# A change to a kernel

A Trainium2 kernel in raw Bass. Each change is traced through the code before it is run; then its result is given, and at the end why.

## The inputs

From the reference program:

~~~python
D_MODEL = 1024
BATCH = 1
SEQ = 256
DEPTH = 1
MEM_LEN = 256
NORM_EPS = 1e-6
SSD_HEAD_DIM = 64
SSD_HEADS = D_MODEL // SSD_HEAD_DIM
SSD_INNER = SSD_HEADS * SSD_HEAD_DIM
SSD_GROUPS = 4
SSD_HEADS_PER_GROUP = SSD_HEADS // SSD_GROUPS
SSD_STATE = 128
SSD_CONV = 4
SSD_CHUNK = 128
SSD_CONV_CH = SSD_INNER + 2 * SSD_GROUPS * SSD_STATE
FOX_HEAD_DIM = 128
FOX_HEADS = D_MODEL // FOX_HEAD_DIM
FOX_INNER = FOX_HEADS * FOX_HEAD_DIM
Q_BLOCK = 128
N_BRANCH = 2
IN_SPLITS = (SSD_INNER, SSD_CONV_CH, SSD_HEADS, FOX_INNER, FOX_INNER, FOX_INNER, FOX_HEADS, N_BRANCH * D_MODEL)
IN_COLS = sum(IN_SPLITS)
X_HEADS = 4
X_HEAD_DIM = D_MODEL // X_HEADS
N_EXPERTS = 32
TOP_K = 4
D_EXPERT = D_MODEL
SWIGLU_ALPHA = 1.702
SWIGLU_LIMIT = 7.0
EXPERT_BLOCK = 128
kernel_name = 'hybrid_ssd_fox_moe_layer'
~~~

The reference program's inputs, by name, type and shape:

~~~text
x: float32 [1, 256, 1024]
mem: float32 [1, 256, 1024]
norm_mix_g: float32 [1, 1024]
w_in: float32 [1, 1024, 8216]
conv_w: float32 [1, 4, 2048]
conv_b: float32 [1, 2048]
dt_bias: float32 [1, 16]
a_log: float32 [1, 16]
d_skip: float32 [1, 16]
ssd_norm_g: float32 [1, 1024]
w_ssd_branch: float32 [1, 1024, 1024]
b_forget: float32 [1, 8]
w_fox_branch: float32 [1, 1024, 1024]
b_gates: float32 [1, 2, 1024]
w_out: float32 [1, 1024, 1024]
norm_cross_g: float32 [1, 1024]
norm_mem_g: float32 [1, 1024]
w_cross_q: float32 [1, 1024, 1024]
w_cross_kv: float32 [1, 1024, 2048]
w_cross_o: float32 [1, 1024, 1024]
norm_ffn_g: float32 [1, 1024]
w_router: float32 [1, 1024, 32]
b_router: float32 [1, 32]
w_expert_in: float32 [1, 32, 1024, 2048]
b_expert_in: float32 [1, 32, 2048]
w_expert_out: float32 [1, 32, 1024, 1024]
b_expert_out: float32 [1, 32, 1024]
norm_final_g: float32 [1024]
~~~

## The kernel

This version passes the check below. Parts that the changes do not touch are left out, as marked.

~~~python
from contextlib import ExitStack
import numpy as np
import concourse.bass as bass
from concourse import mybir
D = 1024
S = 256
P = 128
KT = D // P
TB = S // P
SSD_H, SSD_P = 16, 64
SSD_G = 4
FOX_H = 8
X_H, X_D = 4, 256
NE, TOPK = 32, 4
DE = 1024
SLOTS = 64
MAX_EXTRA = S // SLOTS - 1
MAX_ITEMS = NE + TOPK * S // SLOTS
NI = 64
# ... lines 20 to 22 left out
NO_SLOT = 4096.0
MASKED = -1e30
FOX_SCALE = 128 ** -0.5
X_SCALE = X_D ** -0.5
C_Z, C_XBC, C_DT, C_Q, C_K, C_V, C_F, C_G = 0, 1024, 3072, 3088, 4112, 5136, 6160, 6168
def layer_program(nc, x, mem, norm_mix_g, w_in, conv_w, conv_b, dt_bias, a_log, d_skip, ssd_norm_g,
# ... lines 29 to 33 left out
    AX = mybir.AxisListType
# ... lines 35 to 53 left out
    NU = len(units)
    ON_ACT = {"xbc", "z", "q", "gate", "cq"}
    BY_TOKEN = {"v", "cv"}
    def unit(name, n):
        return next(u for u, (a, b, _) in enumerate(units) if (a, b) == (name, n))
    def drained(u):
        act = units[u][0] in ON_ACT
        return act, sum((units[v][0] in ON_ACT) == act for v in range(u + 1))
# ... lines 62 to 66 left out
    with ExitStack() as ctx:
        def sb(name, shape, dt=f32):
            return ctx.enter_context(nc.sbuf_tensor(name, shape, dt))
        def sem(name):
            return ctx.enter_context(nc.semaphore(name))
        PAGE = 2048
# ... lines 73 to 76 left out
        def tiles(ap, n):
            return ap.rearrange("p (c t) -> p c t", c=n)
# ... lines 79 to 106 left out
        A_, B_, C_ = splits["A"], splits["B"], splits["C"]
        muT = tiles(page(20), KT)
        sq = tiles(page(21), KT)
        xtok = tiles(page(21), TB)
        uT = tiles(page(22), KT)
        hT = tiles(page(23), KT)
        def w_at(at, n):
            return page(12, n, at)
        xgs, xgT, glu, sig, lin, actT, ys = (w_at(512 * j, 512) for j in range(7))
        b2 = w_at(1024, 1024)
        sgT, sg = w_at(3584, 256), w_at(3840, 256)
        b1 = page(22)
        outsb = tiles(page(1), TB)
        late = sb("late", [P, PAGE])
        fmask = late[:, 0:384]
        c_g = late[:, 384:512]
        acT = late[0:24, 512:768]
# ... lines 124 to 129 stand in the diff
        ident = sb("ident", [P, P])
        tri = sb("tri", [P, 384])
        c_d = sb("c_d", [P, P])
        c_s = sb("c_s", [P, P])
# ... lines 134 to 148 stand in the diff
        mx = sb("mx", [P, 2, 2])
        rsum = sb("rsum", [P, 2, 2])
# ... lines 151 to 156 stand in the diff
        def table(n, rows=P):
            at = [next(table_at) for _ in range(n)][0]
            return page(20, 64 * n, at)[0:rows, :]
        def by_block(ap):
            return ap.rearrange("p (b n) -> p b n", b=TB)
        lg, em, msk, gt, posm = (by_block(table(1)) for _ in range(5))
        v8 = sb("v8", [P, TB, 8])
# ... lines 164 to 170 stand in the diff
        igate = by_block(table(2))
        sel, selb = table(2), table(1)
        meta = sb("meta", [1, NI + 1], i32)
        ps = ctx.enter_context(nc.psum_tensor("ps", [P, 8, 512], f32))
        CW, CB, G_MIX, G_CROSS, G_MEM, G_FFN, G_SSD, B_GATE = 0, 64, 80, 88, 96, 104, 112, 120
        ld_x, ld_mem, ld_prm, ld_small = sem("ld_x"), sem("ld_mem"), sem("ld_prm"), sem("ld_small")
        w_loaded = [sem("w_loaded0"), sem("w_loaded1")]
        w_hi_ready, w_lo_ready = sem("w_hi_ready"), sem("w_lo_ready")
        w_done = sem("w_done")
        a_hi_ready, a_lo_ready = sem("a_hi_ready"), sem("a_lo_ready")
        act_drained, dve_drained = sem("act_drained"), sem("dve_drained")
        consts, ld_skip, dsk_ready = sem("consts"), sem("ld_skip"), sem("dsk_ready")
        pool_chain, dve_chain, act_chain = sem("pool_chain"), sem("dve_chain"), sem("act_chain")
        prm_psum, prm_ready = sem("prm_psum"), sem("prm_ready")
        tr_psum, tr_copied, tr_squared = sem("tr_psum"), sem("tr_copied"), sem("tr_squared")
        squared = sem("squared")
        ms_psum, ms_root, st_ready, ms_rows, normed, normed_tiles = (sem("ms_psum"), sem("ms_root"), sem("st_ready"),
                                                       sem("ms_rows"), sem("normed"), sem("normed_tiles"))
# ... lines 189 to 200 left out
                                                  sem("f_rinv"), sem("f_norm"))
        pt_psum, pt_copied, fo_psum, yf_hi, yf_lo = (sem("pt_psum"), sem("pt_copied"), sem("fo_psum"),
                                                     sem("yf_hi"), sem("yf_lo"))
        gate_sig = sem("gate_sig")
        x_psum, x_max, x_exp, x_rinv, x_norm = (sem("x_psum"), sem("x_max"), sem("x_exp"),
                                                sem("x_rinv"), sem("x_norm"))
# ... lines 207 to 212 stand in the diff
            sem("cnt_psum"), sem("extra_ready"), sem("off_psum"), sem("posm_ready"),
            sem("ptr_psum"), sem("ptr_ready"))
        table_ready, item_psum, item_ready, meta_ready = (
            sem("table_ready"), sem("item_psum"), sem("item_ready"), sem("meta_ready"))
        ld_b = sem("ld_b")
        ld_g = sem("ld_g")
# ... lines 219 to 224 left out
        xg_psum, xg_copied, xgt_psum, xgt_ready = (sem("xg_psum"), sem("xg_copied"),
                                                   sem("xgt_psum"), sem("xgt_ready"))
        sgt_psum, sgt_ready, at_psum, at_ready = (sem("sgt_psum"), sem("sgt_ready"),
                                                  sem("at_psum"), sem("at_ready"))
        y_psum, y_ready = sem("y_psum"), sem("y_ready")
# ... lines 230 to 242 left out
        def _(sp_):
# ... lines 244 to 274 left out
            sp_.wait_ge(w_done, 2 * unit("cq", 3) + 2)
# ... lines 276 to 278 left out
            for u in range(unit("cv", 3), unit("co", 2)):
                load(u)
            sp_.wait_ge(xo_psum, X_H)
            load(unit("co", 2))
            chunk(0, 6)
            load(unit("co", 3))
            chunk(0, 7)
            for s in (1, 2):
                chunk(1, s)
            sp_.wait_ge(w_done, 2 * NU)
# ... lines 289 to 295 stand in the diff
                    sp_.wait_ge(e_used, 12 * i + (s + 2))
                    sp_.dma_start(e_slot(s, outside), e_chunk(i + 2, s)).then_inc((x_loaded if outside else e_loaded)[s], 16)
            def last_chunks(i):
                for s in range(XN, 12):
                    sp_.wait_ge(e_used, 12 * i + (s + 2))
                    sp_.dma_start(e_slot(s), e_chunk(i + 1, s)).then_inc(e_loaded[s], 16)
            with sp_.Fori(0, EARLY) as pair:
                first_chunks(2 * pair, False)
                last_chunks(2 * pair)
                first_chunks(2 * pair + 1, True)
# ... lines 306 to 312 left out
            sp_.wait_ge(e_used, 12 * (NE - 1) + 2)
            sp_.dma_start(gfin, norm_final_g.partition_broadcast(P)).then_inc(ld_g, 16)
# ... lines 315 to 327 left out
        def _(pool):
            done = [0]
            def link(ins):
                done[0] += 1
                ins.then_inc(pool_chain, 1)
                pool.wait_ge(pool_chain, done[0])
            nc.gpsimd.memset(ident[:, :], 0.0).then_inc(pool_chain, 1)
            nc.gpsimd.memset(tri[:, :], 1.0).then_inc(pool_chain, 1)
            nc.gpsimd.memset(fmask[:, :], 0.0).then_inc(pool_chain, 1)
            done[0] = 3
            pool.wait_ge(pool_chain, 3)
            nc.gpsimd.affine_select(out=ident[:, :], in_=ident[:, :], compare_op=ALU.not_equal, fill=1.0,
                                    base=0, pattern=[[-1, P]], channel_multiplier=1).then_inc(consts, 1)
            nc.gpsimd.memset(c_d[:, :], 1.0 / D).then_inc(consts, 1)
            nc.gpsimd.memset(eps[:, :], EPS).then_inc(consts, 1)
            for at in (0, 256):
                nc.gpsimd.affine_select(out=tri[:, at:at + P], in_=tri[:, at:at + P], compare_op=ALU.is_ge,
                                        fill=0.0, base=0, pattern=[[1, P]], channel_multiplier=-1).then_inc(consts, 1)
                nc.gpsimd.affine_select(out=fmask[:, at:at + P], in_=fmask[:, at:at + P], compare_op=ALU.is_ge,
                                        fill=MASKED, base=0, pattern=[[-1, P]], channel_multiplier=1).then_inc(consts, 1)
            nc.gpsimd.memset(c_g[:, :], 1.0 / 256).then_inc(consts, 1)
            nc.gpsimd.memset(c_s[:, :], -float(SLOTS)).then_inc(consts, 1)
            link(nc.gpsimd.iota(iotai[:, :, :], pattern=[[0, 2], [1, NI]], base=0, channel_multiplier=0))
            nc.gpsimd.tensor_copy(iota[:, :, :], iotai[:, :, :]).then_inc(consts, 1)
# ... lines 352 to 357 stand in the diff
            pool.dma_start(bdf[:, 16:24], b_forget[0].partition_broadcast(P)).then_inc(ld_small, 16)
            pool.dma_start(alog[:, :], a_log[0].partition_broadcast(P)).then_inc(ld_small, 16)
            pool.dma_start(brt[:, :], b_router[0].partition_broadcast(P)).then_inc(ld_small, 16)
# ... lines 361 to 371 stand in the diff
                nc.gpsimd.tensor_tensor(dm[h % 3], dm[h % 3], cbm[:, h // 4, :], ALU.mult).then_inc(s_mt, 1)
            for h in range(FOX_H):
                pool.wait_ge(f_rinv, h + 1)
                nc.gpsimd.tensor_scalar(ft[h % 2][:, 0:P], ft[h % 2][:, 0:P], rinv[:, h % 2, 0:1], None, ALU.mult).then_inc(f_norm, 1)
                nc.gpsimd.tensor_scalar(ft[h % 2][:, P:384], ft[h % 2][:, P:384], rinv[:, h % 2, 1:2], None, ALU.mult).then_inc(f_norm, 1)
            for h in range(X_H):
                pool.wait_ge(x_rinv, h + 1)
# ... lines 379 to 384 stand in the diff
            idn = ident[:, :]
            def transposes(src, n):
                for j in range(4):
                    if n:
                        pe.wait_ge(tr_copied, 4 * (n - 1) + j + 1)
                    for c in (2 * j, 2 * j + 1):
                        for tb in range(TB):
                            at = (c % 2) * S + tb * P
                            last = nc.tensor.transpose(ps[:, 4 + j, at:at + P], src[:, tb, c * P:(c + 1) * P], idn)
                    last.then_inc(tr_psum, 1)
            def mean_squares(squares, count):
                for tb in range(TB):
                    for c in range(KT):
                        if tb == 0 and c % 2 == 0:
                            pe.wait_ge(squares, count + c // 2 + 1)
                        last = mm(ps[:, 3, 508 + tb:509 + tb], sq[:, c, tb * P:(tb + 1) * P], c_d[:, 0:1],
                                  start=(c == 0), stop=(c == KT - 1))
                last.then_inc(ms_psum, 1)
            def inverse_rows(n):
                pe.wait_ge(st_ready, n + 1)
                for tb in range(TB):
                    last = mm(ps[:, 3, tb * P:(tb + 1) * P], st[:, tb:tb + 1].to_broadcast([P, P]), idn,
                              start=True, stop=True)
                last.then_inc(ms_rows, 1)
            def project(name, n, act, ready=None):
# ... lines 410 to 535 left out
            for g in range(SSD_G):
                for tb in range(TB):
                    at = (g % 2) * S + tb * P
# ... lines 539 to 579 left out
            for h in range(X_H + 1):
# ... lines 581 to 592 left out
                if h >= 1:
                    pe.wait_ge(x_norm, 2 * h)
                    for m in range(TB):
                        for b in range(TB):
                            at = m * S + b * P
# ... lines 598 to 600 left out
                if h < X_H:
                    project("cv", h, B_)
                if h >= 1:
                    pe.wait_ge(dve_drained, drained(unit("cv", y))[1])
                    pe.wait_ge(xpt_copied, y + 1)
                    if y >= 2:
                        pe.wait_ge(ox_lo, y - 1)
                    for j in range(2):
                        for m in range(TB):
                            last = mm(ps[:, 4 + y % 2, j * S:(j + 1) * S],
# ... lines 611 to 664 stand in the diff
            def gather(i1):
                pe.wait_ge(sel_ready, 2 * i1)
                for tb in range(TB):
                    for half in range(2):
                        last = mm(ps[64 * half:64 * (half + 1), 2, :], sel[:, 64 * tb:64 * (tb + 1)],
                                  xtok[:, tb, 512 * half:512 * (half + 1)], start=(tb == 0), stop=(tb == TB - 1))
                last.then_inc(xg_psum, 1)
            def gathered_transposes(i1):
                pe.wait_ge(xg_copied, i1)
                for m in range(4):
                    last = nc.tensor.transpose(ps[:, 2, m * P:(m + 1) * P], xgs[:, m * P:(m + 1) * P], idn)
                last.then_inc(xgt_psum, 1)
            def scatter(each=None):
                for tb in range(TB):
                    for half in range(2):
                        rows = slice(64 * half, 64 * (half + 1))
                        last = mm(ps[:, 4 + 2 * tb + half, :], sgT[rows, tb * P:(tb + 1) * P], ys[rows, :],
                                  start=False, stop=bool(each), skip_group_check=True)
# ... lines 683 to 691 stand in the diff
                pe.wait_ge(xgt_ready, i + 1)
                for s in range(8):
                    if s < XN:
                        pe.wait_ge((x_loaded if outside else e_loaded)[s], loads)
                    else:
                        pe.wait_ge(e_loaded[s], 16 * i + 16)
                    for b in range(2):
                        for half in range(2):
                            last = mm(ps[64 * half:64 * (half + 1), b, :], xg_cols[:, s % 4, s // 4, :],
                                      e_slot(s, outside)[:, b * DE + 512 * half:b * DE + 512 * (half + 1)],
# ... lines 702 to 742 left out
        def _(act):
            A = nc.scalar.activation
            done = [0]
            def link(ins):
                done[0] += 1
                ins.then_inc(act_chain, 1)
                act.wait_ge(act_chain, done[0])
# ... lines 750 to 772 left out
            def step(name, n):
                u = unit(name, n)
                split_weights(u + 1)
                if name not in ON_ACT:
                    return
                act.wait_ge(w_done, 2 * u + 2)
                bank = ps[:, u % PJ, :]
                two = bank.rearrange("p (a b) -> p a b", a=2)
                if name == "xbc":
                    ins = A(xb[:, 2 * n:2 * n + 2, 4:4 + S], two, ACT.Copy)
                elif name == "z":
                    ins = A(zs[:, 2 * n:2 * n + 2, :], two, ACT.Silu)
                elif name == "q":
                    ins = A(qT[:, 2 * n:2 * n + 2, :], two, ACT.Copy, scale=FOX_SCALE)
                elif name == "cq":
                    ins = A(qx[:, 2 * n:2 * n + 2, :], two, ACT.Copy, scale=X_SCALE)
                else:
                    for j in range(2):
                        c = 2 * n + j
                        ins = A(gate[:, c, :], bank[:, j * S:(j + 1) * S], ACT.Identity,
                                bias=prm[:, B_GATE + c:B_GATE + c + 1])
                ins.then_inc(act_drained, 1)
# ... lines 795 to 837 left out
            for h in range(1, FOX_H + 1):
# ... lines 839 to 854 left out
                A(C_[0][:, y, :], ps[:, 5, 0:S], ACT.Copy).then_inc(yf_hi, 1)
            act.wait_ge(act_drained, drained(unit("gate", 7))[1])
            A(gate[:, :, :], gate[:, :, :], ACT.Sigmoid).then_inc(gate_sig, 1)
            for n in range(4):
                step("ssd", n)
            act.wait_ge(w_done, 2 * unit("ssd", 3) + 2)
            for n in range(4):
                step("fox", n)
                act.wait_ge(merge_made, n + 1)
                A(A_[0][:, 2 * n:2 * n + 2, :], merged[:, 2 * n:2 * n + 2, :], ACT.Copy).then_inc(a_hi_ready, 1)
            split_act("mu", muT, B_, normed, 2, 0)
# ... lines 866 to 876 stand in the diff
            split_act("u2", uT, C_, normed_tiles, 4, 1)
            step("ck", 3)
            for n in range(4):
                step("cq", n)
            for h in range(X_H + 1):
                y = h - 1
                if h < X_H:
# ... lines 884 to 886 left out
                    for b in range(TB):
                        A(xp[h % 2][:, S * b:S * (b + 1)], ps[:, 6 + h % 2, S * b:S * (b + 1)], ACT.Exp,
                          bias=mx[:, h % 2, b:b + 1], accum_out=rsum[:, h % 2, b:b + 1]).then_inc(x_exp, 1)
                if h >= 1:
                    act.wait_ge(xpt_psum, y + 1)
                    if y >= 1:
                        act.wait_ge(xo_psum, y)
                    A(xPT, ps[:, 3, :], ACT.Copy).then_inc(xpt_copied, 1)
                if h < X_H:
                    step("cv", h)
# ... lines 897 to 915 stand in the diff
            gathered_copy(1)
            act.wait_ge(meta_ready, 1)
            n_items = act.value_load(meta[0:1, NI:NI + 1], min_val=NE, max_val=MAX_ITEMS)
            with act.Fori(0, n_items) as i:
                act.wait_ge(glu_ready, i + 1)
                A(sig, glu, ACT.Sigmoid, scale=ALPHA).then_inc(sig_ready, 1)
                gathered_copy(i + 2)
                act.wait_ge(sgt_psum, i + 1)
                A(sgT, ps[:, 3, 0:S], ACT.Copy).then_inc(sgt_ready, 1)
                act.wait_ge(at_psum, i + 1)
                A(actT, ps[:, 0, :], ACT.Copy).then_inc(at_ready, 1)
                act.wait_ge(y_psum, i + 1)
                A(ys, ps[:, 3, :], ACT.Copy).then_inc(y_ready, 1)
            for tb in range(TB):
                act.wait_ge(acc_done, tb + 1)
                A(outsb[:, tb, :], ps[:, 4 + 2 * tb:6 + 2 * tb, :].rearrange("p a b -> p (a b)"), ACT.Square,
                  accum_out=smal[:, tb, 2:3]).then_inc(f_sq, 1)
# ... lines 933 to 935 left out
        def _(dve):
            V_ = nc.vector
            done = [0]
            def link(ins):
                done[0] += 1
                ins.then_inc(dve_chain, 1)
                dve.wait_ge(dve_chain, done[0])
# ... lines 943 to 945 left out
            def split_act(name, src, dst, j):
                dve.wait_ge(a_hi_ready, SPLIT[name] + j + 1)
                pair = slice(2 * j, 2 * j + 2)
                V_.tensor_tensor(dst[1][:, pair, :], src[:, pair, :], dst[0][:, pair, :].bitcast(f32),
                                 ALU.subtract).then_inc(a_lo_ready, 1)
            def apply_norm(n, src, dst, gain, name=None, pair=None):
                dve.wait_ge(ms_rows, n + 1)
                for c in range(KT):
                    ins = V_.scalar_tensor_tensor(out=dst[:, c, :], in0=src[:, c, :],
                                                  scalar=prm[:, gain + c:gain + c + 1], in1=ps[:, 3, 0:S],
                                                  op0=ALU.mult, op1=ALU.mult)
                    if name and c % 2 == 1 and c < KT - 1:
                        ins.then_inc(normed_tiles, 1)
                        if c >= 3:
                            split_act(name, dst, pair, c // 2 - 1)
                ins.then_inc(normed, 1)
                if name:
                    dve.wait_ge(normed, n + 1)
                    V_.engine_nop().then_inc(normed_tiles, 1)
                    split_act(name, dst, pair, 2)
                    split_act(name, dst, pair, 3)
# ... lines 967 to 978 left out
            def step(name, n):
                u = unit(name, n)
                split_weights(u + 1)
                if name in ON_ACT:
                    return
                dve.wait_ge(w_done, 2 * u + 2)
                bank = ps[:, u % PJ, :]
                two = bank.rearrange("p (a b) -> p a b", a=2)
                pair = slice(2 * n, 2 * n + 2)
                if name == "k":
                    ins = V_.tensor_copy(kT[:, pair, :], two)
                elif name == "ck":
                    ins = V_.tensor_copy(kxT[:, pair, :], two)
                elif name == "v":
                    ins = V_.tensor_copy(V[:, :, 256 * n:256 * (n + 1)], two)
                elif name == "cv":
                    ins = V_.tensor_copy(Vx[:, :, 256 * n:256 * (n + 1)], two)
                elif name == "ssd":
                    ins = V_.tensor_tensor(merged[:, pair, :], two, gate[:, pair, :], ALU.mult)
                elif name == "fox":
                    link(V_.tensor_tensor(mtmp[:, pair, :], two, gate[:, 8 + 2 * n:10 + 2 * n, :], ALU.mult))
                    ins = V_.tensor_tensor(merged[:, pair, :], merged[:, pair, :], mtmp[:, pair, :], ALU.add)
                else:
                    ins = V_.tensor_tensor(hT[:, pair, :], hT[:, pair, :], two, ALU.add)
                ins.then_inc(dve_drained, 1)
                if name == "fox":
                    dve.wait_ge(dve_drained, drained(u)[1])
                    V_.engine_nop().then_inc(merge_made, 1)
# ... lines 1007 to 1158 left out
            for h in range(X_H + 1):
                if h < X_H:
                    dve.wait_ge(x_psum, h + 1)
                    V_.tensor_reduce(mx[:, h % 2, :], ps[:, 6 + h % 2, :].rearrange("p (a b) -> p a b", a=2), AX.X,
# ... lines 1163 to 1165 left out
                    step("cv", h)
                if h >= 1:
                    y = h - 1
                    dve.wait_ge(ox_hi, h)
                    V_.tensor_tensor(A_[1][:, 2 * y:2 * y + 2, :].rearrange("p a b -> p (a b)"), ps[:, 4 + y % 2, :],
                                     A_[0][:, 2 * y:2 * y + 2, :].rearrange("p a b -> p (a b)").bitcast(f32),
# ... lines 1172 to 1255 stand in the diff
                V_.tensor_scalar(glu, ps[:, 0, :], LIMIT, None, ALU.min).then_inc(glu_ready, 1)
                V_.tensor_scalar(lin, ps[:, 1, :], LIMIT, -LIMIT, ALU.min, ALU.max).then_inc(dve_chain, 1)
                dve.wait_ge(dve_chain, 2 * i + (done[0] + 1))
                V_.scalar_tensor_tensor(out=lin, in0=lin, scalar=1.0, in1=glu, op0=ALU.add, op1=ALU.mult).then_inc(dve_chain, 1)
                dve.wait_ge(dve_chain, 2 * i + (done[0] + 2))
                dve.wait_ge(sig_ready, i + 1)
                V_.tensor_tensor(lin, lin, sig, ALU.mult).then_inc(act_ready, 1)
# ... lines 1263 to 1265 left out
            for tb in range(TB):
                dve.wait_ge(f_root, tb + 1)
                V_.reciprocal(smal[:, tb, 1:2], smal[:, tb, 3:4]).then_inc(f_inverse, 1)
                dve.wait_ge(f_inverse, tb + 1)
                V_.scalar_tensor_tensor(out=outsb[:, tb, :], in0=ps[:, 4 + 2 * tb:6 + 2 * tb, :].rearrange("p a b -> p (a b)"),
                                        scalar=smal[:, tb, 1:2], in1=gfin, op0=ALU.mult, op1=ALU.mult).then_inc(out_ready, 1)
# ... lines 1272 to 1288 left out
~~~

## The check

Each version is built for the chip and then run in the instruction-level simulator with its race detector on. The run must end, and the outputs must be finite and agree with the reference within bounds. A version can fail by a data race, a semaphore race, a deadlock, NaN or inf, wrong values, a read of memory that it has not written, or a refusal by the build. The simulator fills memory that was never written with NaN and refuses most reads of bytes that still belong to an earlier tile.

## Change 1, to the kernel above

~~~diff
--- before.py
+++ after.py
@@ -124,6 +124,9 @@
         wdf = late[:, 768:960].rearrange("p (k n) -> p k n", k=KT)
         prow = late[:, 1024:1152]
         prow2 = late[0:16, 1152:1280]
+        raw, sp, af = (tiles(late[:, at:at + 48], TB) for at in (1280, 1328, 1376))
+        dt = tiles(late[:, 1424:1456], TB)
+        alog, dall = late[:, 1456:1472], late[:, 1472:1488]
         OUTSIDE = [late[:, :], page(18), page(19), page(16), page(17), page(14), page(15)]
         XN = len(OUTSIDE)
         gfin = late[:, 0:D]
@@ -134,15 +137,9 @@
         eps = sb("eps", [P, 1])
         prm = sb("prm", [P, 144])
         bdf = sb("bdf", [P, 24])
-        alog = sb("alog", [P, SSD_H])
         brt = sb("brt", [P, NE])
-        dall = sb("dall", [P, SSD_H])
         dsk = sb("dsk", [P, KT])
         wrt = sb("wrt", [P, KT, NE])
-        raw = sb("raw", [P, TB, 24])
-        sp = sb("sp", [P, TB, 24])
-        dt = sb("dt", [P, TB, SSD_H])
-        af = sb("af", [P, TB, 24])
         actok = sb("actok", [P, TB, 24])
         st = sb("st", [P, TB])
         gst = sb("gst", [P, TB, SSD_G])
@@ -151,6 +148,9 @@
         rinv = sb("rinv", [P, 2, 2])
         iota = sb("iota", [P, 2, NI])
         iotai = sb("iotai", [P, 2, NI], i32)
+        islot = sb("islot", [P, 2, NI])
+        ifurther = sb("ifurther", [NE, 2, NI])
+        fulls = sb("fulls", [NE, MAX_EXTRA])
         rowi = sb("rowi", [P, 1], i32)
         rowf = sb("rowf", [P, 1])
         table_at = iter(range(0, PAGE, 64))
@@ -164,7 +164,9 @@
         i8 = sb("i8", [P, TB, 8], u32)
         i8f = sb("i8f", [P, TB, 8])
         smal = sb("smal", [P, TB, 4])
-        posT, gtT = table(4, NE), table(4, NE)
+        chosen_at = table(4)
+        chosen = chosen_at.rearrange("p (b k e) -> p b k e", b=TB, k=TOPK)
+        posT, gtT, lgT = chosen_at[0:NE, :], table(4, NE), table(4, NE)
         ec = sb("ec", [NE, 8])
         pe1, pe2, pb2 = table(1, NE), table(1, NE), table(1, NE)
         ipos = by_block(table(2))
@@ -207,6 +209,8 @@
         xpt_psum, xpt_copied, xo_psum, ox_hi, ox_lo = (sem("xpt_psum"), sem("xpt_copied"),
                                                        sem("xo_psum"), sem("ox_hi"), sem("ox_lo"))
         tok_psum, tok_ready = sem("tok_psum"), sem("tok_ready")
+        wrt_ready, lgt_psum, lgt_ready, pos_psum, gt_ready = (
+            sem("wrt_ready"), sem("lgt_psum"), sem("lgt_ready"), sem("pos_psum"), sem("gt_ready"))
         lg_psum, lg_ready, top_ready, ex_ready, msk_ready = (
             sem("lg_psum"), sem("lg_ready"), sem("top_ready"), sem("ex_ready"), sem("msk_ready"))
         cnt_psum, extra_ready, off_psum, posm_ready, ptr_psum, ptr_ready = (
@@ -289,7 +293,6 @@
             for item, s in ((0, 10), (0, 11), (1, 3), (1, 4), (1, 5), (1, 6)):
                 chunk(item, s)
             sp_.dma_start(b2[0:NE, :], b_eout[0]).then_inc(ld_b, 16)
-            sp_.wait_ge(tok_psum, 4)
             sp_.dma_start(b1[0:NE, :], b_ein[0]).then_inc(ld_b, 16)
             def first_chunks(i, outside):
                 for s in range(XN):
@@ -352,6 +355,14 @@
             link(nc.gpsimd.iota(rowi[:, :], pattern=[[0, 1]], base=0, channel_multiplier=1))
             nc.gpsimd.tensor_copy(rowf[:, :], rowi[:, :]).then_inc(consts, 1)
             nc.gpsimd.memset(xb[:, :, 0:4], 0.0).then_inc(consts, 1)
+            pool.wait_ge(consts, 12)
+            nc.gpsimd.tensor_scalar(islot[:, :, :], iota[:, :, :], -NO_SLOT, None, ALU.add).then_inc(pool_chain, 1)
+            for b in range(2):
+                nc.gpsimd.tensor_scalar(ifurther[:, b, :], iota[0:NE, 0, :], float(b - NE), None, ALU.add).then_inc(pool_chain, 1)
+            for b in range(MAX_EXTRA):
+                nc.gpsimd.memset(fulls[:, b:b + 1], float(SLOTS * (b + 1))).then_inc(pool_chain, 1)
+            done[0] += 3 + MAX_EXTRA
+            pool.wait_ge(pool_chain, done[0])
             pool.dma_start(wdf[:, :, 0:16], win[:, C_DT:C_DT + 16].rearrange("(k p) n -> p k n", p=P)).then_inc(ld_small, 16)
             pool.dma_start(wdf[:, :, 16:24], win[:, C_F:C_F + 8].rearrange("(k p) n -> p k n", p=P)).then_inc(ld_small, 16)
             pool.dma_start(bdf[:, 0:16], dt_bias[0].partition_broadcast(P)).then_inc(ld_small, 16)
@@ -361,11 +372,15 @@
             pool.dma_start(dall[:, :], d_skip[0].partition_broadcast(P)).then_inc(ld_skip, 16)
             pool.dma_start(wrt[:, :, :], w_router[0].rearrange("(k p) n -> p k n", p=P)).then_inc(ld_small, 16)
             pool.wait_ge(ld_skip, 16)
-            pool.wait_ge(consts, 12)
             for j in range(2):
                 rows = slice(64 * j, 64 * (j + 1))
                 nc.gpsimd.tensor_copy(dsk[rows, :], dall[rows, j:SSD_H:2]).then_inc(dsk_ready, 1)
                 pool.wait_ge(dsk_ready, j + 1)
+            pool.wait_ge(ld_small, 16 * 7)
+            pool.wait_ge(prm_ready, 1)
+            nc.gpsimd.tensor_tensor(wrt[:, :, :], wrt[:, :, :],
+                                    prm[:, G_FFN:G_FFN + KT].unsqueeze(2).to_broadcast([P, KT, NE]),
+                                    ALU.mult).then_inc(wrt_ready, 1)
             pool.wait_ge(cb_ready, SSD_G)
             for h in range(SSD_H):
                 pool.wait_ge(s_exp, h + 1)
@@ -379,6 +394,9 @@
                 for b in range(TB):
                     t = xp[h % 2][:, S * b:S * (b + 1)]
                     nc.gpsimd.tensor_scalar(t, t, rinv[:, h % 2, b:b + 1], None, ALU.mult).then_inc(x_norm, 1)
+            pool.wait_ge(w_done, 2 * NU)
+            nc.gpsimd.memset(ys, 0.0).then_inc(y_ready, 1)
+            nc.gpsimd.memset(sgT, 0.0).then_inc(sgt_ready, 1)
         @block.tensor
         def _(pe):
             mm = nc.tensor.matmul
@@ -611,54 +629,81 @@
                                       Vx[:, m, (2 * y + j) * P:(2 * y + j + 1) * P],
                                       xPT[:, m * S:(m + 1) * S], start=(m == 0), stop=(m == TB - 1))
                     last.then_inc(xo_psum, 1)
+            def logits(n):
+                for c in (2 * n, 2 * n + 1):
+                    last = mm(ps[0:NE, 0, 0:S], wrt[:, c, :], hT[:, c, :], start=(c == 0), stop=(c == KT - 1))
+                return last
+            def pair_squares(n):
+                pe.wait_ge(squared, 4 + n + 1)
+                for c in (2 * n, 2 * n + 1):
+                    for tb in range(TB):
+                        last = mm(ps[:, 3, 508 + tb:509 + tb], sq[:, c, tb * P:(tb + 1) * P], c_d[:, 0:1],
+                                  start=(c == 0 and tb == 0), stop=(c == KT - 1), skip_group_check=True)
+                return last
+            def by_token(c):
+                for tb in range(TB):
+                    last = mm(ps[:, 4 + 2 * tb + c // 4, (c % 4) * P:(c % 4 + 1) * P],
+                              hT[:, c, tb * P:(tb + 1) * P], idn, start=(c % 4 == 0), stop=False,
+                              skip_group_check=True)
+                    if c % 4 == 3:
+                        last.then_inc(tok_psum, 1)
+            def pair(n):
+                pe.wait_ge(dve_drained, drained(unit("co", n))[1])
+                if n == 1:
+                    pe.wait_ge(wrt_ready, 1)
+                    logits(0)
+                if n >= 1:
+                    logits(n)
+                pair_squares(n)
+                by_token(2 * n)
+                by_token(2 * n + 1)
             project("co", 0, A_, (ox_lo, 0, 2))
-            for n in range(1, 4):
-                project("co", n, A_)
-            mean_squares(squared, 4)
-            inverse_rows(3)
-            pe.wait_ge(normed, 4)
-            for tb in range(TB):
-                for k in range(KT):
-                    last = mm(ps[:, 3, 256 + NE * tb:256 + NE * (tb + 1)], uT[:, k, tb * P:(tb + 1) * P], wrt[:, k, :],
-                              start=(k == 0), stop=(k == KT - 1))
+            project("co", 1, A_)
+            pair(0)
+            project("co", 2, A_)
+            pair(1)
+            project("co", 3, A_)
+            pair(2)
+            pe.wait_ge(dve_drained, drained(unit("co", 3))[1])
+            logits(3).then_inc(lgt_psum, 1)
+            pair_squares(3).then_inc(ms_psum, 1)
+            by_token(6)
+            pe.wait_ge(lgt_ready, 1)
+            for tb in range(TB):
+                last = nc.tensor.transpose(ps[:, 1, NE * tb:NE * (tb + 1)], lgT[:, tb * P:(tb + 1) * P], ident[0:NE, 0:NE])
             last.then_inc(lg_psum, 1)
-            for j in range(4):
-                tb, half = j // 2, j % 2
-                for c in range(4):
-                    last = nc.tensor.transpose(ps[:, 4 + j, c * P:(c + 1) * P],
-                                               uT[:, 4 * half + c, tb * P:(tb + 1) * P], idn)
-                last.then_inc(tok_psum, 1)
-            pe.wait_ge(msk_ready, TB)
+            by_token(7)
+            pe.wait_ge(msk_ready, 1)
+            mm(ps[0:NE, 2, 0:1], msk[:, 0, :], tri[:, P:P + 1], start=True, stop=False)
+            mm(ps[0:NE, 2, 0:1], msk[:, 1, :], tri[:, P:P + 1], start=False, stop=True).then_inc(cnt_psum, 1)
             mm(ps[:, 0, 0:NE], tri[:, 0:P], msk[:, 0, :], start=True, stop=True)
             mm(ps[:, 0, NE:2 * NE], tri[:, P:2 * P], msk[:, 0, :], start=True, stop=False)
-            mm(ps[:, 0, NE:2 * NE], tri[:, 0:P], msk[:, 1, :], start=False, stop=True)
-            mm(ps[0:NE, 0, 64:65], msk[:, 0, :], tri[:, P:P + 1], start=True, stop=False)
-            mm(ps[0:NE, 0, 64:65], msk[:, 1, :], tri[:, P:P + 1], start=False, stop=True).then_inc(cnt_psum, 1)
-            for j in range(4):
-                tb, half = j // 2, j % 2
-                pe.wait_ge(tok_ready, j + 1)
-                for c in range(4):
-                    mm(ps[:, 4 + j, c * P:(c + 1) * P], hT[:, 4 * half + c, tb * P:(tb + 1) * P], idn,
-                       start=(c == 0), stop=False, skip_group_check=True)
+            mm(ps[:, 0, NE:2 * NE], tri[:, 0:P], msk[:, 1, :], start=False, stop=True).then_inc(pos_psum, 1)
             pe.wait_ge(extra_ready, 1)
             mm(ps[0:NE, 1, 0:1], tri[0:NE, 0:NE], ec[:, 1:2], start=True, stop=True)
             mm(ps[0:1, 1, 1:2], tri[0:NE, P:P + 1], ec[:, 1:2], start=True, stop=True).then_inc(off_psum, 1)
             pe.wait_ge(posm_ready, 1)
             for tb in range(TB):
-                nc.tensor.transpose(ps[0:NE, 2, tb * P:(tb + 1) * P], posm[:, tb, :], idn)
-                last = nc.tensor.transpose(ps[0:NE, 2, S + tb * P:S + (tb + 1) * P], gt[:, tb, :], idn)
+                last = nc.tensor.transpose(ps[0:NE, 2, tb * P:(tb + 1) * P], posm[:, tb, :], idn)
+            last.then_inc(ptr_psum, 1)
+            pe.wait_ge(gt_ready, 1)
+            for tb in range(TB):
+                last = nc.tensor.transpose(ps[0:NE, 3, tb * P:(tb + 1) * P], gt[:, tb, :], idn)
             last.then_inc(ptr_psum, 1)
             pe.wait_ge(table_ready, 1)
+            pe.wait_ge(ptr_ready, 1)
+            for tb in range(TB):
+                mm(ps[:, 0, 128 + NI * tb:128 + NI * (tb + 1)], posT[:, tb * P:(tb + 1) * P], pe1[:, :], start=True, stop=False)
+                last = mm(ps[:, 0, 128 + NI * tb:128 + NI * (tb + 1)], c_s[0:NE, :], pb2[:, :], start=False, stop=True)
+            last.then_inc(item_psum, 1)
             pe.wait_ge(ptr_ready, 2)
             for tb in range(TB):
-                mm(ps[:, 0, 128 + NI * tb:128 + NI * (tb + 1)], posT[:, tb * P:(tb + 1) * P], pe1[:, :], start=True, stop=False)
-                mm(ps[:, 0, 128 + NI * tb:128 + NI * (tb + 1)], c_s[0:NE, :], pb2[:, :], start=False, stop=True)
-                mm(ps[:, 0, 256 + NI * tb:256 + NI * (tb + 1)], gtT[:, tb * P:(tb + 1) * P], pe1[:, :], start=True, stop=True)
-            mm(ps[0:1, 0, 384:384 + NI], rowf[0:NE, :], pe1[:, :], start=True, stop=True).then_inc(item_psum, 1)
+                mm(ps[:, 1, 256 + NI * tb:256 + NI * (tb + 1)], gtT[:, tb * P:(tb + 1) * P], pe1[:, :], start=True, stop=True)
+            mm(ps[0:1, 1, 384:384 + NI], rowf[0:NE, :], pe1[:, :], start=True, stop=True).then_inc(item_psum, 1)
             pe.wait_ge(ld_b, 32)
-            for j in range(4):
-                tb, half = j // 2, j % 2
-                mm(ps[:, 4 + j, :], gtT[:, tb * P:(tb + 1) * P], b2[0:NE, half * 512:(half + 1) * 512],
+            pe.wait_ge(tok_ready, 4)
+            def output_bias(j):
+                mm(ps[:, 4 + j, :], gtT[:, (j // 2) * P:(j // 2 + 1) * P], b2[0:NE, (j % 2) * 512:(j % 2 + 1) * 512],
                    start=False, stop=False, skip_group_check=True)
             xg_cols = xgT.rearrange("p (m a j) -> p m a j", m=4, a=2)
             at_cols = actT.rearrange("p (m a j) -> p m a j", m=4, a=2)
@@ -683,9 +728,13 @@
                     if each:
                         last.then_inc(each, 1)
                 return last
+            output_bias(0)
+            gather(1)
+            output_bias(1)
+            gathered_transposes(1)
+            output_bias(2)
+            output_bias(3)
             pe.wait_ge(item_ready, 2)
-            gather(1)
-            gathered_transposes(1)
             pe.wait_ge(meta_ready, 1)
             n_items = pe.value_load(meta[0:1, NI:NI + 1], min_val=NE, max_val=MAX_ITEMS)
             def item(i, outside, loads):
@@ -866,11 +915,11 @@
             step("ck", 0)
             for n in range(4):
                 step("out", n)
-            def norm_squares(name):
-                for n in range(4):
-                    act.wait_ge(dve_drained, drained(unit(name, n))[1])
-                    A(sq[:, 2 * n:2 * n + 2, :], hT[:, 2 * n:2 * n + 2, :], ACT.Square).then_inc(squared, 1)
-            norm_squares("out")
+            def pair_square(name, n):
+                act.wait_ge(dve_drained, drained(unit(name, n))[1])
+                A(sq[:, 2 * n:2 * n + 2, :], hT[:, 2 * n:2 * n + 2, :], ACT.Square).then_inc(squared, 1)
+            for n in range(4):
+                pair_square("out", n)
             step("ck", 1)
             root(2)
             step("ck", 2)
@@ -897,19 +946,27 @@
                 if h >= 1:
                     act.wait_ge(xo_psum, y + 1)
                     A(A_[0][:, 2 * y:2 * y + 2, :].rearrange("p a b -> p (a b)"), ps[:, 4 + y % 2, :], ACT.Copy).then_inc(ox_hi, 1)
+            step("co", 0)
             for n in range(4):
-                step("co", n)
-            norm_squares("co")
+                if n < 3:
+                    step("co", n + 1)
+                pair_square("co", n)
             root(3)
-            for j in range(4):
-                act.wait_ge(tok_psum, j + 1)
-                A(xtok[:, j // 2, 512 * (j % 2):512 * (j % 2 + 1)], ps[:, 4 + j, :], ACT.Copy).then_inc(tok_ready, 1)
+            def tokens(tb):
+                for half in range(2):
+                    act.wait_ge(tok_psum, 2 * half + 2)
+                    A(xtok[:, tb, 512 * half:512 * (half + 1)], ps[:, 4 + 2 * tb + half, :], ACT.Copy,
+                      scale=st[:, tb:tb + 1]).then_inc(tok_ready, 1)
+            act.wait_ge(st_ready, 4)
+            tokens(0)
             act.wait_ge(top_ready, 1)
             for tb in range(TB):
                 A(em[:, tb, :], lg[:, tb, :], ACT.Exp, bias=smal[:, tb, 0:1]).then_inc(ex_ready, 1)
+            tokens(1)
             act.wait_ge(ptr_psum, 1)
             A(posT[:, :], ps[0:NE, 2, 0:S], ACT.Copy).then_inc(ptr_ready, 1)
-            A(gtT[:, :], ps[0:NE, 2, S:2 * S], ACT.Copy).then_inc(ptr_ready, 1)
+            act.wait_ge(ptr_psum, 2)
+            A(gtT[:, :], ps[0:NE, 3, 0:S], ACT.Copy).then_inc(ptr_ready, 1)
             def gathered_copy(i1):
                 act.wait_ge(xg_psum, i1)
                 A(xgs, ps[:, 2, :], ACT.Copy).then_inc(xg_copied, 1)
@@ -1172,84 +1229,88 @@
                                      ALU.subtract).then_inc(ox_lo, 1)
             for n in range(4):
                 step("co", n)
+            dve.wait_ge(lgt_psum, 1)
+            V_.tensor_copy(lgT[:, :], ps[0:NE, 0, 0:S]).then_inc(lgt_ready, 1)
             inverse(3)
-            apply_norm(3, hT, uT, G_FFN)
             dve.wait_ge(lg_psum, 1)
-            for tb in range(TB):
-                last = V_.tensor_tensor(lg[:, tb, :], ps[:, 3, 256 + NE * tb:256 + NE * (tb + 1)], brt[:, :], ALU.add)
+            dve.wait_ge(st_ready, 4)
+            for tb in range(TB):
+                last = V_.scalar_tensor_tensor(out=lg[:, tb, :], in0=ps[:, 1, NE * tb:NE * (tb + 1)], scalar=st[:, tb:tb + 1],
+                                               in1=brt[:, :], op0=ALU.mult, op1=ALU.add)
             link(last)
             for tb in range(TB):
-                link(V_.max(v8[:, tb, :], lg[:, tb, :]))
-                link(V_.max_index(i8[:, tb, :], v8[:, tb, :], lg[:, tb, :]))
+                last = V_.max(v8[:, tb, :], lg[:, tb, :])
+            link(last)
             V_.tensor_scalar(smal[:, :, 0], v8[:, :, 0], -1.0, None, ALU.mult).then_inc(top_ready, 1)
+            for tb in range(TB):
+                last = V_.max_index(i8[:, tb, :], v8[:, tb, :], lg[:, tb, :])
+            link(last)
             link(V_.tensor_copy(i8f[:, :, :], i8[:, :, :]))
             for tb in range(TB):
-                link(V_.tensor_scalar(msk[:, tb, :], iota[:, 0, 0:NE], i8f[:, tb, 0:1], None, ALU.is_equal))
-                for k in range(1, TOPK):
-                    ins = V_.scalar_tensor_tensor(out=msk[:, tb, :], in0=iota[:, 0, 0:NE], scalar=i8f[:, tb, k:k + 1],
-                                                  in1=msk[:, tb, :], op0=ALU.is_equal, op1=ALU.add)
-                    if k < TOPK - 1:
-                        link(ins)
-                ins.then_inc(msk_ready, 1)
-            dve.wait_ge(msk_ready, 2)
+                last = V_.tensor_tensor(chosen[:, tb, :, :], iota[:, 0, 0:NE].unsqueeze(1).to_broadcast([P, TOPK, NE]),
+                                        i8f[:, tb, 0:TOPK].unsqueeze(2).to_broadcast([P, TOPK, NE]), ALU.is_equal)
+            link(last)
+            for tb in range(TB):
+                last = V_.tensor_reduce(msk[:, tb, :], chosen[:, tb, :, :].rearrange("p k e -> p e k"), AX.X, ALU.add)
+            last.then_inc(msk_ready, 1)
+            dve.wait_ge(cnt_psum, 1)
+            link(V_.tensor_copy(ec[:, 0:1], ps[0:NE, 2, 0:1]))
+            V_.scalar_tensor_tensor(out=ec[:, 4:4 + MAX_EXTRA], in0=fulls[:, :], scalar=ec[:, 0:1], in1=tri[0:NE, P:P + MAX_EXTRA],
+                                    op0=ALU.is_lt, op1=ALU.mult, accum_out=ec[:, 1:2]).then_inc(extra_ready, 1)
+            dve.wait_ge(pos_psum, 1)
+            dve.wait_ge(msk_ready, 1)
+            V_.scalar_tensor_tensor(out=posm[:, :, :], in0=msk[:, :, :], scalar=-(NO_SLOT + 1.0),
+                                    in1=ps[:, 0, 0:2 * NE].rearrange("p (a b) -> p a b", a=2),
+                                    op0=ALU.mult, op1=ALU.add).then_inc(posm_ready, 1)
             dve.wait_ge(ex_ready, 2)
             for tb in range(TB):
-                link(V_.scalar_tensor_tensor(out=gt[:, tb, :], in0=em[:, tb, :], scalar=1.0, in1=msk[:, tb, :],
-                                             op0=ALU.mult, op1=ALU.mult, accum_out=smal[:, tb, 1:2]))
+                last = V_.scalar_tensor_tensor(out=gt[:, tb, :], in0=em[:, tb, :], scalar=1.0, in1=msk[:, tb, :],
+                                               op0=ALU.mult, op1=ALU.mult, accum_out=smal[:, tb, 1:2])
+            link(last)
             link(V_.reciprocal(smal[:, :, 1], smal[:, :, 1]))
             for tb in range(TB):
-                V_.tensor_scalar(gt[:, tb, :], gt[:, tb, :], smal[:, tb, 1:2], None, ALU.mult)
-            link(V_.tensor_scalar(posm[:, :, :], msk[:, :, :], -(NO_SLOT + 1.0), NO_SLOT, ALU.mult, ALU.add))
-            dve.wait_ge(cnt_psum, 1)
-            V_.tensor_tensor(posm[:, :, :], posm[:, :, :], ps[:, 0, 0:2 * NE].rearrange("p (a b) -> p a b", a=2),
-                             ALU.add).then_inc(posm_ready, 1)
-            link(V_.tensor_copy(ec[:, 0:1], ps[0:NE, 0, 64:65]))
-            link(V_.tensor_scalar(ec[:, 1:2], ec[:, 0:1], float(SLOTS), None, ALU.is_gt))
-            for b in range(2, MAX_EXTRA + 1):
-                ins = V_.scalar_tensor_tensor(out=ec[:, 1:2], in0=ec[:, 0:1], scalar=float(SLOTS * b), in1=ec[:, 1:2],
-                                              op0=ALU.is_gt, op1=ALU.add)
-                if b < MAX_EXTRA:
-                    link(ins)
-            ins.then_inc(extra_ready, 1)
+                last = V_.tensor_scalar(gt[:, tb, :], gt[:, tb, :], smal[:, tb, 1:2], None, ALU.mult)
+            last.then_inc(gt_ready, 1)
             dve.wait_ge(extra_ready, 1)
             dve.wait_ge(off_psum, 1)
-            link(V_.tensor_scalar(ec[:, 3:4], ps[0:NE, 1, 0:1], float(NE), None, ALU.add))
-            link(V_.tensor_tensor(ec[:, 2:3], ec[:, 3:4], ec[:, 1:2], ALU.subtract))
-            link(V_.tensor_scalar(ec[:, 4:5], ec[:, 2:3], -1.0, None, ALU.add))
-            link(V_.tensor_scalar(pe2[:, :], iota[0:NE, 0, :], ec[:, 3:4], None, ALU.is_lt))
-            link(V_.scalar_tensor_tensor(out=pe2[:, :], in0=iota[0:NE, 0, :], scalar=ec[:, 2:3], in1=pe2[:, :],
+            V_.tensor_scalar(meta[0:1, NI:NI + 1], ps[0:1, 1, 1:2], float(NE), None, ALU.add)
+            V_.tensor_copy(ec[:, 3:4], ps[0:NE, 1, 0:1])
+            link(V_.tensor_tensor(ec[:, 2:3], ps[0:NE, 1, 0:1], ec[:, 1:2], ALU.subtract))
+            link(V_.tensor_scalar(pe2[:, :], ifurther[:, 0, :], ec[:, 3:4], None, ALU.is_lt))
+            link(V_.scalar_tensor_tensor(out=pe2[:, :], in0=ifurther[:, 0, :], scalar=ec[:, 2:3], in1=pe2[:, :],
                                          op0=ALU.is_ge, op1=ALU.mult))
-            V_.scalar_tensor_tensor(out=pb2[:, :], in0=iota[0:NE, 0, :], scalar=ec[:, 4:5], in1=pe2[:, :],
+            V_.scalar_tensor_tensor(out=pb2[:, :], in0=ifurther[:, 1, :], scalar=ec[:, 2:3], in1=pe2[:, :],
                                     op0=ALU.subtract, op1=ALU.mult)
-            V_.tensor_scalar(meta[0:1, NI:NI + 1], ps[0:1, 1, 1:2], float(NE), None, ALU.add)
             V_.tensor_tensor(pe1[:, :], pe2[:, :], ident[0:NE, 0:NI], ALU.add).then_inc(table_ready, 1)
             dve.wait_ge(item_psum, 1)
             V_.tensor_copy(ipos[:, :, :], ps[:, 0, 128:256].rearrange("p (a b) -> p a b", a=2)).then_inc(item_ready, 1)
-            V_.tensor_copy(igate[:, :, :], ps[:, 0, 256:384].rearrange("p (a b) -> p a b", a=2)).then_inc(item_ready, 1)
-            V_.tensor_copy(meta[0:1, 0:NI], ps[0:1, 0, 384:384 + NI]).then_inc(meta_ready, 1)
-            dve.wait_ge(meta_ready, 1)
-            dve.wait_ge(w_done, 2 * NU)
+            dve.wait_ge(item_ready, 1)
             dve.wait_ge(table_ready, 1)
             def selection(i, i1):
                 for tb in range(TB):
-                    V_.tensor_scalar(sel[:, 64 * tb:64 * (tb + 1)], iota[:, 0, :], ipos[:, tb, bass.ds(i, 1)], None,
+                    V_.tensor_scalar(sel[:, 64 * tb:64 * (tb + 1)], islot[:, 0, :], ipos[:, tb, bass.ds(i, 1)], None,
                                      ALU.is_equal).then_inc(sel_ready, 1)
             def bias_row(i):
                 V_.tensor_copy(selb[0:NE, :], pe1[:, bass.ds(i, 1)].to_broadcast([NE, SLOTS])).then_inc(selb_ready, 1)
             def gathered_columns(i1):
                 dve.wait_ge(xgt_psum, i1)
-                V_.tensor_copy(xgT, ps[:, 2, :]).then_inc(xgt_ready, 1)
+                V_.tensor_tensor(xgT.rearrange("p (m a j) -> p m a j", m=4, a=2),
+                                 ps[:, 2, :].rearrange("p (m a j) -> p m a j", m=4, a=2),
+                                 prm[:, G_FFN:G_FFN + KT].rearrange("p (a m) -> p m a", a=2).unsqueeze(3).to_broadcast([P, 4, 2, SLOTS]),
+                                 ALU.mult).then_inc(xgt_ready, 1)
             selection(0, 1)
             bias_row(0)
-            V_.memset(ys, 0.0).then_inc(y_ready, 1)
-            V_.memset(sgT, 0.0).then_inc(sgt_ready, 1)
+            dve.wait_ge(item_psum, 2)
+            V_.tensor_copy(igate[:, :, :], ps[:, 1, 256:384].rearrange("p (a b) -> p a b", a=2)).then_inc(item_ready, 1)
+            V_.tensor_copy(meta[0:1, 0:NI], ps[0:1, 1, 384:384 + NI]).then_inc(meta_ready, 1)
+            dve.wait_ge(meta_ready, 1)
             gathered_columns(1)
             n_items = dve.value_load(meta[0:1, NI:NI + 1], min_val=NE, max_val=MAX_ITEMS)
             with dve.Fori(0, n_items) as i:
                 dve.wait_ge(xg_psum, i + 1)
                 selection(i + 1, i + 2)
                 for tb in range(TB):
-                    V_.tensor_scalar(sg[:, P * tb:P * (tb + 1)], iota[:, :, :].rearrange("p a b -> p (a b)"),
+                    V_.tensor_scalar(sg[:, P * tb:P * (tb + 1)], islot[:, :, :].rearrange("p a b -> p (a b)"),
                                      ipos[:, tb, bass.ds(i, 1)], igate[:, tb, bass.ds(i, 1)],
                                      ALU.is_equal, ALU.mult).then_inc(sg_ready, 1)
                 dve.wait_ge(h_psum, i + 1)
~~~

### Trace

1. The diff, hunk by hunk.
   - raw, sp, af, dt, alog and dall move into `late[:, 1280:1488]`; islot, ifurther and fulls are new.
   - chosen (table space) is aliased by posT; lgT is new; five semaphores are new.
   - sync drops its `tok_psum` wait before the b1 load.
   - pool builds the constants, scales wrt by a gain, and zeroes ys and sgT.
   - PE takes logits from hT in bank 0, squares in bank 3, tokens in banks 4-7, counts in bank 2, and gate rows in banks 3 and 1.
   - ACT squares per pair and fills xtok with a scale.
   - DVE gets a new routing chain, and the gain moves into xgT.

2. Does `late` overlap itself? prow2 ends at 1280. raw is 1280-1328, sp to 1376, af to 1424, dt to 1456, alog to 1472, dall to 1488. They are disjoint from fmask, c_g, acT, wdf and prow. gfin is 0:1024 and comes late. OUTSIDE[0] covers all of `late`; its first load lies in left-out lines, as do the last reads of dt and af. The same region held fmask and c_g, used in phases as late as these, so nothing printed points to an overlap in time.

3. Space. The highest page named is 23, giving 24 x 8192 = 196608 bytes if pages have no other backing. With late 8192 that is 204800. ident, tri, c_d and c_s add 3072. eps, prm, bdf, brt, dsk and wrt add 4+576+96+128+32+1024 = 1860. actok, st and gst add 232; mx, rsum and rinv 48; iota and iotai 1024; islot and ifurther 1024; fulls 12; rowi and rowf 8; v8, i8 and i8f 192; smal and ec 64; meta 260. The sum is 212596. The Trainium skill's SBUF page leaves about 208 KiB, so a few hundred bytes remain. Rounding each to 32 bytes adds about 204, and it still fits. The six moved tensors freed 832 bytes, without which it would not. Left-out allocations cannot be added.

4. Tables. Page 20 has 32 slots of 64. Five, then chosen 4 (9), gtT 4 (13), lgT 4 (17), pe1/pe2/pb2 (20), ipos 2, igate 2 (24), sel 2, selb 1: 27. chosen needs 2x4x32 = 256 columns, exactly four slots. Can posT overwrite chosen early? The reduce gives `msk_ready`; posm waits for it, then come `posm_ready`, the PE transposes, `ptr_psum` 1, and only then the ACT copy. Closed.

5. Pool counts. consts: ident, c_d, eps, four selects, c_g, c_s, iota, rowf, xb = 12, so the moved wait is met by pool itself. pool_chain: 3+2 = 5, then islot 1, ifurther 2, fulls 3 give 11; `3 + MAX_EXTRA` is 6. Matches. `ld_small`: wdf twice, bdf twice, alog, brt, wrt = 7, so 112 is the full total. `prm_ready` 1 is incremented in left-out lines; G_FFN = 104 lies within the first 128 columns.
   Who orders DVE's reads of islot and fulls? Pool waits on pool_chain, later increments `wrt_ready`; PE waits for that before logits, and DVE waits `lgt_psum`. Transitive.

6. Is bank 0 free for logits? NU and PJ are not printed. The widths suggest 8+4+4+4+4+8 and seven groups of 4, so 60 units; with banks 0-2 co takes 56..59, in banks 2,0,1,2. Bank 0 is co 1's. `logits(0)` runs in pair(1), after the co 1 drain wait. co 3 then uses bank 2 while bank 0 accumulates. lg transposes use bank 1 after co 2's drain; counts use bank 2 after co 3's.

7. Squares: `start=(c == 0 and tb == 0)`. Column 508 clears bank 3's bits; column 509 finds a clear bit and overwrites, then both accumulate. The waits on squared are 5, 6, 7, 8, after four from "out". Could ACT and PE block each other? ACT: step 0, step 1, square 0, step 2, square 1, step 3, square 2, square 3. PE: co 0, co 1, pair 0, co 2, pair 1, co 3, pair 2. Each square needs only a drain of an already projected unit. No cycle.

8. Tokens: c = 0..3 fill banks 4 and 6, c = 4..7 banks 5 and 7. `tok_psum` is 2 after c 3 and 4 after c 7. ACT waits 2 for half 0 and 4 for half 1. Before that, banks 4 and 5 held the cross output, whose reads co 0's ox_lo wait covers, and banks 6 and 7 the scores, covered through x_norm. These matmuls leave `stop=False` under `skip_group_check=True`, and ACT reads the open group; the skill's PSUM page says that the hardware allows a synchronised mid-group read. Bias matmuls follow `tok_ready` 4 with set bits, so they add onto h.
   xtok shares page 21 with sq. ACT waits `st_ready` 4, which follows root(3) and `ms_psum`, after PE's last sq read.

9. Is the norm preserved? lg = (hT by gained wrt) x st + brt. xtok is h x st; the gain arrives in xgT. Transposed column (m, a, j) holds dimension 512a+128m+p, so chunk 4a+m; `"p (a m) -> p m a"` picks that gain. Three free dimensions on in1 fit a 3-D pattern; one input is PSUM, one SBUF.

10. Slot arithmetic. posm is now count - 4097 for chosen experts and count otherwise, 4096 below before. islot is iota - 4096. Rank 70 gives -4026-64 = -4090 in the first extra item, slot 6. An unchosen value is at least -192 after three extras, never in -4096..-4033. An empty item has 0 and matches nothing.
   Extras: (64,128,192 < count) summed against `tri[:, P:P+3]`, which is ones. For count 130 that is 2, as before. pe2 compares iota-32 with off and off-extra; pb2 uses iota-31, so it starts at 1.

11. Bank conflicts in routing. DVE copies bank 0 to lgT before `lgt_ready`; PE's next bank 0 write follows `msk_ready`. The count copy from bank 2 precedes `posm_ready`, which guards the posm transposes. Gate transposes go to bank 3, whose square sums root(3) has read. ACT reads bank 2 while PE writes bank 3. Bank 1 offsets are read before `table_ready` on the FIFO DVE; PE waits that before gate rows. igate and meta reads are covered by `item_ready` 2 and `meta_ready` before the loop.

12. Removed waits. b1 goes to page 22, uT's page; uT is no longer written for the last norm, and w_done 2*NU follows the u2 splits through PE. DVE's dropped w_done wait guarded page 12; its xgT write now follows `xgt_psum`, later in PE order. b2 spans 1024:2048, clear of xgs and xgT, while gather runs among the biases.
    Pool's zeroing: ys at 3072, sgT at 3584, after w_done. y_ready and sgt_ready still start at 1; the PE waits on them are in left-out lines. ACT's first increments need sgt_psum and y_psum, issued by PE after its scatter by what the zeroing implies.

13. No printed line fails. The riskiest new access is ACT's read of open token groups and their reuse, closed by `pe.wait_ge(tok_ready, 4)`; next is the thin space margin. The forecast is a pass, with doubt left to the unseen PE loop and allocations.

Verdict before the run: it passes the check (chance of passing: 80 in 100).

### Result

The version passed the check.

## Why change 1 passed

A near version failed with a data race:

~~~text
PsumBankConflict: PSUM bank conflict (core 0): PE WRITE(ps) and the earlier DVE READ(ps) both use PSUM bank 1, partitions 0-31, and nothing orders them: the earlier instruction is DVE instruction #460 and engine PE is only synchronized with DVE instructions through #459.
Prior Instruction I-6475 : DVE TensorScalarPtr out=[dt.int32@meta_set+64:[[65, 1], [1, 1]]] in=[dt.float32@ps_set+513:[[4096, 1], [1, 1]], 32] op0=AluOpType.add reverse0=False op1=AluOpType.bypass reverse1=False apply_transpose=False is_tensor_scalar_addr=False is_scalar_tensor_tensor=False is_tensor_tensor_scan=False negate_second_output=False 
[cut]
~~~

From that version to this one:

~~~diff
--- before.py
+++ after.py
@@ -1274,4 +1274,5 @@
             dve.wait_ge(extra_ready, 1)
             dve.wait_ge(off_psum, 1)
+            V_.tensor_scalar(meta[0:1, NI:NI + 1], ps[0:1, 1, 1:2], float(NE), None, ALU.add)
             V_.tensor_copy(ec[:, 3:4], ps[0:NE, 1, 0:1])
             link(V_.tensor_tensor(ec[:, 2:3], ps[0:NE, 1, 0:1], ec[:, 1:2], ALU.subtract))
@@ -1282,5 +1283,4 @@
                                     op0=ALU.subtract, op1=ALU.mult)
             V_.tensor_tensor(pe1[:, :], pe2[:, :], ident[0:NE, 0:NI], ALU.add).then_inc(table_ready, 1)
-            V_.tensor_scalar(meta[0:1, NI:NI + 1], ps[0:1, 1, 1:2], float(NE), None, ALU.add)
             dve.wait_ge(item_psum, 1)
             V_.tensor_copy(ipos[:, :, :], ps[:, 0, 128:256].rearrange("p (a b) -> p a b", a=2)).then_inc(item_ready, 1)
~~~

The tightest place is PSUM bank 1. The change moves the gate matmuls there: `ps[:, 1, 256 + NI * tb:256 + NI * (tb + 1)]`, plus the row at `ps[0:1, 1, 384:384 + NI]`. Bank 1 also holds the offsets that DVE reads from `ps[0:1, 1, 1:2]` and `ps[0:NE, 1, 0:1]`. PE reaches those writes after `pe.wait_ge(table_ready, 1)` and two ptr_ready waits. ptr_ready is incremented by ACT after `ptr_psum`, which PE gives behind `posm_ready` and `gt_ready`, both earlier on DVE than these reads, so among these only table_ready covers DVE's reads.

This version reads meta's value right after `dve.wait_ge(off_psum, 1)`, before the pe1 instruction that increments table_ready. The near version read it after pe1. Its message fits: PE was synchronized through #459, which is likely pe1, and #460 is the named `DVE TensorScalarPtr` writing meta.

The kernel before the change read meta's value before pe1 too, and its gate matmuls wrote bank 0; after the offsets, PE's next printed bank 1 writes came in the item loop, after `pe.wait_ge(meta_ready, 1)`.

The rule, two engines on one PSUM bank and the same partitions must be ordered, stands in the message and in the Trainium skill's PSUM page, which states it by bank and quadrant.

The trace in hindsight. Step 11 decided it: "Bank 1 offsets are read before `table_ready`" is the property that the near version lacked. Step 13 nevertheless ranked the open token groups and the space margin as riskiest and did not single out that read. The recount gives 212596 bytes, a few hundred spare, 27 table slots, 11 on pool_chain and 112 on ld_small. Steps 2, 3, 6, 8 and 12 rest partly on left-out lines or a guess: first load of `late`, other allocations, NU and PJ, inverse and root, the PE loop waits. The pass settles that the build accepts the space and that the checker finds no fault in the open-group reads; it settles nothing about the chip.

To carry over. When a change moves a matmul output into a PSUM bank that another engine still reads, list every read of that bank and check that each stands before the increment that releases the writer.
